# A change to a kernel

A Trainium2 kernel in raw Bass. Each change is traced through the code before it is run; then its result is given, and at the end why.

## The inputs

From the reference program:

~~~python
D_MODEL = 2048
BATCH = 1
SEQ = 512
DEPTH = 1
DEC_BATCH = 8
DEC_SEQ = 4
PAST_LEN = 4096
PAGE_SIZE = 128
HEAD_DIM = 128
N_META = 16
H_ATT = D_MODEL // 256
H_CONV = D_MODEL // 512
H_MLSTM = D_MODEL // 512
D_ATT = H_ATT * HEAD_DIM
D_CONV = H_CONV * HEAD_DIM
D_MLSTM = H_MLSTM * HEAD_DIM
D_MIX = D_ATT + D_CONV + D_MLSTM
CONV_WIDTH = 3
D_FF = 4 * D_MODEL
Q_BLOCK = 128
CHUNK = 128
D_IN = 3 * D_ATT + 3 * D_CONV + 4 * D_MLSTM + 2 * H_MLSTM
ALPHA = (2 * DEPTH) ** 0.25
BETA_INIT = (8 * DEPTH) ** -0.25
SB_SCALE = HEAD_DIM ** -0.5
SB_BIAS_INIT = -6.0
MLSTM_K_SCALE = HEAD_DIM ** -0.5
LN_EPS = 1e-5
RMS_EPS = 1e-6
kernel_name = 'hymba_sb_conv_mlstm_step'
_drawn_inputs = setup_inputs
def setup_inputs(seed: int = 0) -> dict:
    key = jax.random.key(seed)
    ks = jax.random.split(key, 23)
    f32 = jnp.float32
    n_pages = PAST_LEN // PAGE_SIZE
    n_phys = (DEC_BATCH * n_pages * 5) // 4
    def nrm(k, shape, scale=1.0):
        return jax.random.normal(k, shape, f32) * scale
    page_table = jax.random.permutation(ks[4], n_phys)[: DEC_BATCH * n_pages]
    page_table = page_table.reshape(DEC_BATCH, n_pages).astype(jnp.int32)
    return {
        'x_prompt': nrm(ks[0], (BATCH, SEQ, D_MODEL)),
        'x_sample': nrm(ks[1], (DEC_BATCH, DEC_SEQ, D_MODEL)),
        'cache_k': nrm(ks[2], (DEPTH, n_phys, PAGE_SIZE, H_ATT, HEAD_DIM)),
        'cache_v': nrm(ks[3], (DEPTH, n_phys, PAGE_SIZE, H_ATT, HEAD_DIM)),
        'page_table': page_table,
        'state_conv': nrm(ks[5], (DEPTH, DEC_BATCH, CONV_WIDTH - 1, D_CONV)),
        'state_C': nrm(ks[6], (DEPTH, DEC_BATCH, H_MLSTM, HEAD_DIM, HEAD_DIM), 0.1),
        'state_n': nrm(ks[7], (DEPTH, DEC_BATCH, H_MLSTM, HEAD_DIM), 0.1),
        'state_m': nrm(ks[8], (DEPTH, DEC_BATCH, H_MLSTM)),
        'meta_tokens': nrm(ks[9], (N_META, D_MODEL)),
        'w_in': nrm(ks[10], (DEPTH, D_MODEL, D_IN), D_MODEL ** -0.5),
        'sb_bias': SB_BIAS_INIT + nrm(ks[22], (DEPTH, H_ATT), 0.1),
        'conv_w': nrm(ks[11], (DEPTH, CONV_WIDTH, D_CONV), CONV_WIDTH ** -0.5),
        'b_i': nrm(ks[12], (DEPTH, H_MLSTM), 0.1),
        'b_f': 3.0 + nrm(ks[13], (DEPTH, H_MLSTM), 0.5),
        'g_mix': 1.0 + nrm(ks[14], (DEPTH, D_MIX), 0.05),
        'w_out': nrm(ks[15], (DEPTH, D_MIX, D_MODEL), BETA_INIT * D_MIX ** -0.5),
        'ln1_g': 1.0 + nrm(ks[16], (DEPTH, D_MODEL), 0.05),
        'ln1_b': nrm(ks[17], (DEPTH, D_MODEL), 0.02),
        'w_up': nrm(ks[18], (DEPTH, D_MODEL, D_FF), D_MODEL ** -0.5),
        'w_down': nrm(ks[19], (DEPTH, D_FF, D_MODEL), BETA_INIT * D_FF ** -0.5),
        'ln2_g': 1.0 + nrm(ks[20], (DEPTH, D_MODEL), 0.05),
        'ln2_b': nrm(ks[21], (DEPTH, D_MODEL), 0.02),
    }
def setup_inputs(seed=0):
    import zlib
    import numpy as np
    out = dict(_drawn_inputs(seed))
    spreads = {}
    factors = {'ln1_b': 2.687, 'ln2_b': 2.772}
    for name, (base, spread) in spreads.items():
        noise = np.random.default_rng([zlib.crc32(name.encode()), seed]).standard_normal(out[name].shape)
        drawn = base * np.exp(spread * noise) if base else spread * noise
        out[name] = __import__('jax').numpy.asarray(drawn.astype(out[name].dtype))
    for name, factor in factors.items():
        out[name] = (out[name] * factor).astype(out[name].dtype)
    return out
~~~

## The kernel

This version passes the check below. Parts that the changes do not touch are left out, as marked.

~~~python
from contextlib import ExitStack
import concourse.bass as bass
from concourse import mybir
F32 = mybir.dt.float32
F32R = mybir.dt.float32r
I32 = mybir.dt.int32
ALU = mybir.AluOpType
ACT = mybir.ActivationFunctionType
P = 128
D = 2048
KT = D // P
NMETA, SEQ = 16, 512
TP = NMETA + SEQ
NB, NQ = 8, 4
NS = NB * NQ
T = TP + NS
HALF = T // 2
NTT = 5
TAIL = T - 4 * P
TT = [(t * P, P if t < 4 else TAIL) for t in range(NTT)]
HA, HC, HM = 8, 4, 4
HD = 128
NPAGE, PAGE = 32, 128
DFF = 4 * D
SCALE = HD ** -0.5
ALPHA = 2 ** 0.25
RMS_EPS, LN_EPS = 1e-6, 1e-5
LOW = -1e30
U_ATT, U_CONV, U_ML = 1, 1 + 3 * HA, 1 + 3 * HA + 3 * HC
# ... lines 30 to 33 left out
    def __init__(self, eng, sem, base=0):
        self.eng, self.sem, self.base, self.n = eng, sem, base, 0
# ... lines 36 to 39 left out
    def restart(self, base):
        self.base, self.n = base, 0
def flat(ap):
    return ap.rearrange("p a b -> p (a b)")
def two(ap):
    return ap.rearrange("p (a b) -> p a b", a=2)
def every_partition(ap, n):
    return bass.AP(ap.tensor, ap.offset, [[0, P], [1, n]])
def phase_mix(nc, dram, keep):
    ident, ones, hT, qs, tn_dram = keep["ident"], keep["ones"], keep["hT"], keep["qs"], dram["tn_dram"]
    with ExitStack() as ctx:
        def sb(name, shape, dt=F32):
            return ctx.enter_context(nc.sbuf_tensor("mix_" + name, shape, dt))
        def sem(name):
            return ctx.enter_context(nc.semaphore("mix_" + name))
        def ps(name, shape):
            return ctx.enter_context(nc.psum_tensor("mix_" + name, shape, F32))
        xh, xl = sb("xh", [P, KT, T], F32R), sb("xl", [P, KT, T], F32R)
        raw = [sb(f"raw{i}", [P, KT, P]) for i in range(2)]
        wh = [sb(f"wh{i}", [P, KT, P], F32R) for i in range(2)]
        wl = [sb(f"wl{i}", [P, KT, P], F32R) for i in range(2)]
# ... lines 61 to 95 left out
        G = [ps(f"G{i}", [P, 2, 512]) for i in range(2)]
# ... lines 97 to 100 left out
        raw_full = [sem(f"raw_full{i}") for i in range(2)]
        hi_done, lo_done, unit_done, evac_done = sem("hi_done"), sem("lo_done"), sem("unit_done"), sem("evac_done")
        consts, small_in, masks = sem("consts"), sem("small_in"), sem("masks")
# ... lines 104 to 185 left out
            def unit(u, parity, first=False):
                pe.wait_ge(lo_done, u + 1)
                if not first:
                    pe.wait_ge(evac_done, u - 1)
                for half in range(2):
                    cols = slice(half * HALF, (half + 1) * HALF)
                    out = G[parity][:, half, 0:HALF]
                    for k in range(KT):
                        mm(out, wh[parity][:, k, :], xh[:, k, cols], start=(k == 0), stop=False)
                        mm(out, wh[parity][:, k, :], xl[:, k, cols], start=False, stop=False)
                        last = mm(out, wl[parity][:, k, :], xh[:, k, cols], start=False, stop=(k == KT - 1))
                last.then_inc(unit_done, 1)
# ... lines 198 to 361 left out
        def _(ac):
            A = nc.scalar.activation
# ... lines 364 to 370 left out
            def split(u, parity, uses, first=False):
                ac.wait_ge(raw_full[parity], uses)
                if not first:
                    ac.wait_ge(unit_done, u - 1)
                A(wh[parity][:, :, :], raw[parity][:, :, :], ACT.Copy).then_inc(hi_done, 1)
# ... lines 376 to 496 left out
        def _(dv):
# ... lines 498 to 506 left out
            def split(u, parity):
                dv.wait_ge(hi_done, u + 1)
                V.tensor_tensor(wl[parity][:, :, :], raw[parity][:, :, :], wh[parity][:, :, :].bitcast(F32),
                                ALU.subtract).then_inc(lo_done, 1)
# ... lines 511 to 632 left out
            def mlstm_head(m, last_head):
# ... lines 634 to 677 left out
                for k in range(NTT):
                    kr = NMETA if k == 4 else P
                    ins = V.tensor_scalar(vw[0:kr, k, :], kvn[0:kr, 0, k, :], ecol[0:kr, k, 0:1], None, ALU.mult)
# ... lines 681 to 694 left out
                for b in range(NB):
                    ins = V.tensor_scalar(vw[0:TAIL, b, :], kvn[0:TAIL, 0, 4, :], ecol[0:TAIL, 4, 1 + b:2 + b], None, ALU.mult)
# ... lines 697 to 703 left out
                for b in range(NB):
                    last = NQ * b + NQ - 1
                    ins = V.scalar_tensor_tensor(c0[:, b, :], c0[:, b, :], sbc[:, last:last + 1],
# ... lines 707 to 710 left out
            base = step.base + step.n
# ... lines 712 to 717 left out
        def _(po):
            G_ = nc.gpsimd
            step = Chain(po, pool)
            def select(ap, op, base, pattern, fill):
                return G_.affine_select(out=ap, in_=ap, compare_op=op, fill=fill, base=base, pattern=pattern,
                                        channel_multiplier=1)
# ... lines 724 to 743 left out
            step(G_.affine_select(out=mask_le[:, :], in_=mask_le[:, :], compare_op=ALU.is_ge, fill=0.0, base=0,
                                  pattern=[[1, P]], channel_multiplier=-1))
# ... lines 746 to 748 left out
            step(G_.affine_select(out=same, in_=same, compare_op=ALU.is_ge, fill=0.0, base=NQ - 1,
                                  pattern=[[NQ, TAIL // NQ], [0, NQ]], channel_multiplier=-1))
            step(G_.memset(mask_tail[0:NMETA, 512:TP], 1.0))
            step(G_.tensor_copy(mask_tail_le[:, :], mask_tail[:, 512:T]))
            step(G_.affine_select(out=mask_tail_le[:, :], in_=mask_tail_le[:, :], compare_op=ALU.is_ge, fill=0.0, base=0,
                                  pattern=[[1, TAIL]], channel_multiplier=-1))
            step(select(mask_tail[:, 512:T], ALU.is_gt, 0, [[-1, TAIL]], 0.0))
            step(G_.affine_select(out=mask_tail[:, 0:512], in_=mask_tail[:, 0:512], compare_op=ALU.is_ge, fill=0.0,
                                  base=NMETA - 1, pattern=[[0, 512]], channel_multiplier=-1))
            po.sem_inc(masks, 1)
            po.sem_inc(kv_free, 1)
# ... lines 760 to 763 left out
            with po.Fori(0, HA) as h:
# ... lines 765 to 775 left out
                po.sem_inc(kv_free, 1)
            po.wait_ge(tn_done, HA)
# ... lines 778 to 801 left out
def phase_decode(nc, dram, keep):
    ident, ones, hT, qs = keep["ident"], keep["ones"], keep["hT"], keep["qs"]
# ... lines 804 to 807 left out
    with ExitStack() as ctx:
        def sb(name, shape, dt=F32):
            return ctx.enter_context(nc.sbuf_tensor("dec_" + name, shape, dt))
        def sem(name):
            return ctx.enter_context(nc.semaphore("dec_" + name))
        def ps(name, shape):
            return ctx.enter_context(nc.psum_tensor("dec_" + name, shape, F32))
# ... lines 815 to 821 left out
        o_sb = sb("o_sb", [P, 2 * HD])
        pages = sb("pages", [1, NB * NPAGE], I32)
        brow = sb("brow", [P, 1])
        tnrow = sb("tnrow", [1, NB, HA, NQ])
        mrow = sb("mrow", [1, NJ, 4, 2, NQ])
# ... lines 827 to 851 stand in the diff
            def load_k(b, s):
                if not (isinstance(b, int) and b == 0 and s < 2):
                    sp.wait_ge(kt_done, 8 * b + s - 1)
                for quarter in range(4):
# ... lines 856 to 874 left out
                    load_k(b, s)
                    load_v(b - 1, s)
            for s in range(STEPS):
                load_v(NB - 1, s)
# ... lines 879 to 884 stand in the diff
            def queries(b):
                for g in range(2):
                    for quarter in range(4):
                        for db in range(4):
                            c = 8 * quarter + NQ * g
                            ins = G_.tensor_copy(qd[32 * quarter:32 * (quarter + 1), :, g, db, c:c + NQ],
# ... lines 891 to 896 stand in the diff
        @block.vector
        def _(dv):
# ... lines 899 to 905 stand in the diff
            ins.then_inc(bias_row_done, 1)
            dv.wait_ge(consts, 1)
            def k_transpose(b, s):
                dv.wait_ge(k_in[s % 2], 64 * (4 * b + s // 2 + 1))
                if not (isinstance(b, int) and b == 0 and s < 2):
                    dv.wait_ge(qk_done, 8 * b + s - 1)
                V.transpose(flat(kT[s % 2][:, :, :, :, :].rearrange("p r h b i -> p r (h b i)")), flat(k_nat[s % 2][:, :, :]))\
                    .then_inc(kt_done, 1)
            def stick(b):
# ... lines 915 to 921 left out
                for w in (2, 1, 0):
                    ins = V.tensor_tensor(mrow[:, :, w, :, :], mrow[:, :, w + 1, :, :], total[:, :, w + 1, :, :], ALU.mult)
                    if w:
                        step(ins)
                ins.then_inc(m_done, 1)
# ... lines 927 to 932 left out
            def add_output(b):
                dv.wait_ge(oT_ps, b + 1)
                for g in range(2):
                    src = X7[:, g * P:(g + 1) * P].rearrange("p (j c) -> p j c", j=NJ)[:, :, NQ * g:NQ * (g + 1)]
# ... lines 937 to 944 stand in the diff
                step.restart(D_B * b)
                for s in range(STEPS):
# ... lines 947 to 952 stand in the diff
            A = nc.scalar.activation
            ac.wait_ge(bias_ps, 1)
            A(brow[:, :], X6[:, P:P + 1], ACT.Copy).then_inc(bias_done, 1)
            ac.wait_ge(bias_done, 1)
            def probabilities(b):
                ac.wait_ge(qk_done, 8 * b + 8)
                A(prob[:, :].rearrange("p (a n) -> p a n", a=2), S[:, :, :], ACT.Sigmoid, bias=brow[:, 0:1], scale=SCALE)\
                    .then_inc(p_done, 1)
                ac.wait_ge(aT_ps, b + 1)
                for n, x in enumerate((X6, X7)):
                    ins = A(aT[:, 4 * n:4 * n + 4, :, :, :].rearrange("p s j w c -> p (s j w c)"), x[:, :], ACT.Copy)
                ins.then_inc(aT_done, 1)
# ... lines 965 to 970 stand in the diff
                probabilities(b)
            output(NB - 1)
        @block.tensor
        def _(pe):
            mm, tr = nc.tensor.matmul, nc.tensor.transpose
            def scores(b, s):
                pe.wait_ge(kt_done, 8 * b + s + 1)
                if s == 0:
                    pe.wait_ge(q_done, b + 1)
# ... lines 980 to 993 left out
            def join(b):
                pe.wait_ge(t_done, b + 1)
                mm(X6[0:1, 0:P], left[:, 1024:1025], ident[:, :], start=True, stop=True).then_inc(t_ps, 1)
# ... lines 997 to 1004 left out
            def out_transpose(b):
                pe.wait_ge(o_copied, b + 1)
                for g in range(2):
                    last = tr(X7[:, g * P:(g + 1) * P], o_sb[:, g * HD:(g + 1) * HD], ident[:, :])
                last.then_inc(oT_ps, 1)
                pe.wait_ge(o_added, b + 1)
            pe.wait_ge(bias_row_done, 1)
            mm(X6[:, P:P + 1], bias_row[:, :, :, :, :].rearrange("a j w g q -> a (j w g q)"), ones[0:1, 0:1], start=True, stop=True)\
                .then_inc(bias_ps, 1)
# ... lines 1014 to 1019 stand in the diff
                    scores(b, s)
# ... lines 1021 to 1028 stand in the diff
        mm(out, w_hi[wk], x_hi[:, xk, cols], start=(n == 0), stop=False)
# ... lines 1030 to 1035 stand in the diff
    y = hT
    with ExitStack() as ctx:
        def sb(name, shape, dt=F32):
            return ctx.enter_context(nc.sbuf_tensor("out_" + name, shape, dt))
# ... lines 1040 to 1062 stand in the diff
        def _(sp):
            w_out = dram["w_out"][0].rearrange("(k p) n -> p k n", p=P)
            def load(u, parity):
                sp.dma_start(raw[parity][:, :, :], w_out[:, :, bass.ds(u * P, P)]).then_inc(raw_full[parity], 16)
                sp.dma_start(xr[parity][:, :, :], dram["x_scratch"][:, :, bass.ds(u, 1), :].rearrange("c p a t -> p (c a) t"))\
# ... lines 1068 to 1070 left out
            with nc.allow_non_contiguous_dma("three vectors of the width"):
                for n, name in enumerate(("g_mix", "ln1_g", "ln1_b")):
                    sp.dma_start(vecs[:, n, :], dram[name][0].rearrange("(k p) -> p k", p=P)).then_inc(small_in, 16)
            with sp.Fori(1, KT // 2) as i:
                for s in range(2):
                    u = 2 * i + s
                    sp.wait_ge(lo_done, u - 1)
# ... lines 1078 to 1097 stand in the diff
                    ins = G_.tensor_copy(total[:, :], y[:, 0, :])
                else:
                    po.wait_ge(total_done, n)
                    ins = G_.tensor_tensor(total[:, :], total[:, :], y[:, n, :], ALU.add)
                ins.then_inc(total_done, 1)
# ... lines 1103 to 1145 stand in the diff
            def split(u, parity, fills, first):
                ac.wait_ge(raw_full[parity], 16 * fills)
# ... lines 1148 to 1165 stand in the diff
            for s in range(2):
                split(KT + s, s, KT // 2 + 1, False)
            ac.wait_ge(mean_ps, 1)
# ... lines 1169 to 1178 stand in the diff
                ac.wait_ge(t_done, k + 1)
                A(y[:, k, :], y[:, k, :], ACT.Identity, scale=vecs[:, 1, k:k + 1], bias=vecs[:, 2, k:k + 1]).then_inc(x1_done, 1)
                ac.wait_ge(x1_done, k + 1)
                A(mh[:, k, :], y[:, k, :], ACT.Copy).then_inc(x1h_done, 1)
        @block.vector
        def _(dv):
            V = nc.vector
            step = Chain(dv, dve)
            def split(u, parity):
# ... lines 1188 to 1207 stand in the diff
                dv.wait_ge(unit_done, u + 1)
                out = y[:, bass.ds(u, 1), :].rearrange("p a (c n) -> p (a c) n", c=2)
                step(V.scalar_tensor_tensor(out, two(xr[parity][:, 0, :]), ALPHA, G[parity][:, :, 0:HALF], ALU.mult, ALU.add))
                V.scalar_tensor_tensor(out, two(xr[parity][:, 1, :]), ALPHA, out, ALU.mult, ALU.add).then_inc(y_done, 1)
            residual(0, 0, 1)
            split(2, 0)
# ... lines 1214 to 1231 stand in the diff
            for k in range(KT):
                V.tensor_tensor(y[:, k, :], y[:, k, :], rs[:, :], ALU.mult).then_inc(t_done, 1)
                if k >= 2:
                    dv.wait_ge(x1h_done, k - 1)
                    V.tensor_tensor(ml[:, k - 2, :], y[:, k - 2, :], mh[:, k - 2, :].bitcast(F32), ALU.subtract).then_inc(x1l_done, 1)
            for k in (KT - 2, KT - 1):
                dv.wait_ge(x1h_done, k + 1)
                V.tensor_tensor(ml[:, k, :], y[:, k, :], mh[:, k, :].bitcast(F32), ALU.subtract).then_inc(x1l_done, 1)
def phase_ff(nc, dram, keep, big):
    mh, ml, raw, wh, wl = (big[x] for x in ("mh", "ml", "raw", "wh", "wl"))
    y = keep["hT"]
    FB = 4
    NBLK = DFF // (FB * P)
    NCOL = D // (FB * P)
    UB = FB + NCOL
    with ExitStack() as ctx:
        def sem(name):
            return ctx.enter_context(nc.semaphore("ff_" + name))
# ... lines 1250 to 1256 stand in the diff
        block = ctx.enter_context(nc.Block())
        HALVES = [slice(0, HALF), slice(HALF, T)]
        @block.sync
        def _(sp):
# ... lines 1261 to 1268 stand in the diff
            def load_down(u, parity, b, n):
# ... lines 1270 to 1277 stand in the diff
                for j in range(NCOL):
                    load_down(FB + UB * b + FB + j, j % 2, b, j)
            for j in range(NCOL):
                load_down(FB + UB * (NBLK - 1) + j, j % 2, NBLK - 1, j)
# ... lines 1282 to 1286 left out
        def _(pe):
            mm = nc.tensor.matmul
            def up(u, t, parity, first):
                pe.wait_ge(lo_done, u + 1)
                if not first:
                    pe.wait_ge(relu_done, t - 1)
                for c, cols in enumerate(HALVES):
                    last = product(mm, G[parity][:, c, 0:HALF], [wh[parity][:, k, :] for k in range(KT)],
                                   [wl[parity][:, k, :] for k in range(KT)], mh, ml, [(k, k) for k in range(KT)], cols)
                last.then_inc(up_ps, 1)
            def down(u, b, parity, j, ub, first):
                pe.wait_ge(lo_done, u + 1)
                if j == 0:
                    pe.wait_ge(ul_done, FB * b + FB)
                for n in range(FB):
                    if not (first and j == 0 and n < 2):
                        pe.wait_ge(y_done, KT * b + FB * j + n - 1)
                    w, v = ([x[parity][:, FB * k + n, :] for k in range(FB)] for x in (wh, wl))
# ... lines 1305 to 1312 stand in the diff
                    for j in range(FB):
                        up(u0 + j, FB * (b + 1) + j, j % 2, False)
                    u0 = u0 + FB
                for j in range(NCOL):
                    down(u0 + j, b, j % 2, j, ub, first)
            body(0, 0, True, False)
            with pe.Fori(0, (NBLK - 2) // 2) as i:
                for s in range(2):
                    body(2 * i + 1 + s, 1 - s, False, False)
            body(NBLK - 1, 1, False, True)
# ... lines 1323 to 1330 stand in the diff
            def relu(t, j, first=False):
                ac.wait_ge(up_ps, t + 1)
                if not first:
                    ac.wait_ge(ul_done, t - 1)
                A(two(u2[j % 2][:, :]), G[j % 2][:, :, 0:HALF], ACT.Relu).then_inc(relu_done, 1)
            def high(t, j, ub):
                ac.wait_ge(u2_done, t + 1)
                A(uh[ub][:, j, :], u2[j % 2][:, :], ACT.Copy).then_inc(uh_done, 1)
# ... lines 1339 to 1349 stand in the diff
                            relu(FB - 2 + j, FB - 2 + j)
                            split(u0 + j, j, f0 + 1)
                            high(FB - 2 + j, FB - 2 + j, 0)
                        else:
                            split(u0 + j, j, f0 + 1, downs=KT * b - FB * (1 - j))
# ... lines 1355 to 1358 left out
                for j in range(NCOL):
                    if j < 2:
                        relu(FB * b + 2 * FB - 2 + j, FB - 2 + j)
                        split(u0 + FB + j, j, f0 + 3)
                        high(FB * b + 2 * FB - 2 + j, FB - 2 + j, 1 - ub)
                    else:
                        split(u0 + FB + j, j % 2, f0 + 4, downs=KT * b + FB * (j - 1))
            ff_block(0, 0, True)
            with ac.Fori(0, (NBLK - 2) // 2) as i:
# ... lines 1368 to 1374 stand in the diff
        def _(dv):
            V = nc.vector
            def split(u, parity):
                dv.wait_ge(hi_done, u + 1)
                V.tensor_tensor(wl[parity][:, :, :], raw[parity][:, :, :], wh[parity][:, :, :].bitcast(F32), ALU.subtract)\
                    .then_inc(lo_done, 1)
# ... lines 1381 to 1383 left out
            def low(t, j, ub):
                dv.wait_ge(uh_done, t + 1)
                V.tensor_tensor(ul[ub][:, j, :], u2[j % 2][:, :], uh[ub][:, j, :].bitcast(F32), ALU.subtract).then_inc(ul_done, 1)
            def add(b, n):
# ... lines 1388 to 1391 left out
                V.tensor_tensor(out, out, G[2 + n % 2][:, :, 0:HALF], ALU.add).then_inc(y_done, 1)
            dv.sem_inc(lo_done, 2)
# ... lines 1394 to 1399 left out
            def ff_block(b, ub, first):
                u0, t0 = FB + UB * b, FB * b + FB
# ... lines 1402 to 1439 left out
def phase_end(nc, dram, keep):
    ident, y = keep["ident"], keep["hT"]
    with ExitStack() as ctx:
        def sb(name, shape):
            return ctx.enter_context(nc.sbuf_tensor("end_" + name, shape, F32))
        def sem(name):
            return ctx.enter_context(nc.semaphore("end_" + name))
# ... lines 1447 to 1450 left out
        eps = sb("eps", [P, 1])
        X = [ctx.enter_context(nc.psum_tensor(f"end_X{i}", [P, 4, 512], F32)) for i in range(2)]
        small_in, consts, y_ps, moments, sd_done, scale_done, norm_done, gain_done, out_ready, dve = (sem(x) for x in (
# ... lines 1454 to 1457 left out
        def _(sp):
            sp.dma_start(gain[:, :], every_partition(dram["ln2_g"], D)).then_inc(small_in, 16)
            sp.dma_start(offset[:, :], every_partition(dram["ln2_b"], D)).then_inc(small_in, 16)
# ... lines 1461 to 1482 left out
        def _(dv):
# ... lines 1484 to 1490 left out
            dv.wait_ge(small_in, 32)
            for t, (t0, r) in enumerate(TT):
                s = t % 2
                dv.wait_ge(y_ps, t + 1)
                for k in range(4):
                    ins = V.bn_stats(stats[0:r, k, :], X[s][0:r, k, :])
                step(ins)
                V.bn_aggr(mv[0:r, s, 0:2], stats[0:r, :, :].rearrange("p a b -> p (a b)")).then_inc(moments, 1)
                dv.wait_ge(sd_done, t + 1)
# ... lines 1500 to 1506 left out
        def _(ac):
            A = nc.scalar.activation
            ac.wait_ge(consts, 1)
            for t, (t0, r) in enumerate(TT):
                s = t % 2
                ac.wait_ge(moments, t + 1)
                A(mv[0:r, s, 2:3], mv[0:r, s, 1:2], ACT.Sqrt, bias=eps[0:r, 0:1]).then_inc(sd_done, 1)
# ... lines 1514 to 1516 left out
                A(out[s][0:r, :].rearrange("p (a b) -> p a b", a=4), X[s][0:r, :, :], ACT.Identity,
                  scale=mv[0:r, s, 2:3], bias=mv[0:r, s, 3:4]).then_inc(norm_done, 1)
        @block.gpsimd
        def _(po):
            nc.gpsimd.memset(eps[:, :], LN_EPS).then_inc(consts, 1)
            po.wait_ge(small_in, 32)
            for t, (t0, r) in enumerate(TT):
                o = out[t % 2][0:r, :]
                po.wait_ge(gain_done, t + 1)
                nc.gpsimd.tensor_tensor(o, o, offset[0:r, :], ALU.add).then_inc(out_ready, 1)
def phase_mlp(nc, dram, keep):
    with ExitStack() as ctx:
# ... lines 1529 to 1534 stand in the diff
_INS = ["x_prompt", "x_sample", "cache_k", "cache_v", "page_table", "state_conv", "state_C", "state_n", "state_m",
        "meta_tokens", "w_in", "sb_bias", "conv_w", "b_i", "b_f", "g_mix", "w_out", "ln1_g", "ln1_b", "w_up", "w_down",
        "ln2_g", "ln2_b"]
_OUTS = [("y_prompt", (1, SEQ, D)), ("y_sample", (NB, NQ, D)),
         ("k_prompt", (1, 1, TP, HA, HD)), ("v_prompt", (1, 1, TP, HA, HD)), ("conv_prompt", (1, 1, 2, HC * HD)),
         ("C_prompt", (1, 1, HM, HD, HD)), ("n_prompt", (1, 1, HM, HD)), ("m_prompt", (1, 1, HM)),
         ("k_sample", (1, NB, NQ, HA, HD)), ("v_sample", (1, NB, NQ, HA, HD)), ("conv_sample", (1, NB, 2, HC * HD)),
         ("C_sample", (1, NB, HM, HD, HD)), ("n_sample", (1, NB, HM, HD)), ("m_sample", (1, NB, HM))]
def program(nc, dram):
    with ExitStack() as ctx:
        def sb(name, shape):
            return ctx.enter_context(nc.sbuf_tensor(name, shape, F32))
        keep = {
            "ident": sb("ident", [P, P]), "ones": sb("ones", [P, P]),
            "hT": sb("hT", [P, KT, T]),
# ... lines 1550 to 1554 left out
def kernel(**inputs):
# ... lines 1556 to 1559 left out
    arrays, dram = {}, {}
    for name in _INS:
        a = np.ascontiguousarray(inputs[name])
        arrays["in_" + name] = a
        dram[name] = nc.dram_tensor("in_" + name, a.shape, mybir.dt.from_np(a.dtype), kind="ExternalInput").ap()
    for name, shape in _OUTS:
        dram[name] = nc.dram_tensor("out_" + name, shape, F32, kind="ExternalOutput").ap()
    dram["x_scratch"] = nc.dram_tensor("x_scratch", (2, P, KT, T), F32, kind="Internal").ap()
    dram["tn_dram"] = nc.dram_tensor("tn_scratch", (NS, HA), F32, kind="Internal").ap()
# ... lines 1569 to 1571 left out
~~~

## The check

Each version is built for the chip and then run in the instruction-level simulator with its race detector on. The run must end, and the outputs must be finite and agree with the reference within bounds. A version can fail by a data race, a semaphore race, a deadlock, NaN or inf, wrong values, a read of memory that it has not written, or a refusal by the build. The simulator fills memory that was never written with NaN and refuses most reads of bytes that still belong to an earlier tile. The race detector takes semaphore waits and drains, with what follows from them, as order. Queue order serves between TensorE's matmuls and transposes, except in the row-tile case below; on another engine it does not order a compute instruction's write after an earlier compute instruction's read, whatever the distance. It also counts as data races, when nothing orders them, two engines on one PSUM bank and 32-partition quadrant, reads included; two matmuls from different row tiles of one tiling mode into one bank and quadrant; and two Pool instructions in which different Q7 cores both read or both write the same 16 partitions, the cores being counted from each operand's start partition. A wait on an engine's compute instruction covers its earlier compute instructions. Most reads of SBUF or PSUM bytes last written under another tensor's name are refused, padding included.

## Change 1, to the kernel above

~~~diff
--- before.py
+++ after.py
@@ -827,25 +827,37 @@
         bias8 = sb("bias8", [1, HA])
         bias_row = sb("bias_row", [1, NJ, 4, 2, NQ])
         mcol = sb("mcol", [P, 1])
+        sq = [sb(f"sq{i}", [P, T]) for i in range(4)]
+        sd, rs = sb("sd", [P, T]), sb("rs", [P, T])
+        pick = sb("pick", [P, 63])
+        spread = sb("spread", [P, KT, P])
+        g_mix = sb("g_mix", [P, KT])
+        eps = sb("eps", [P, 1])
+        R, R2 = ps("R", [P, 2, 512]), ps("R2", [P, 512])
         S = ps("S", [P, 2, 512])
         O = ps("O", [P, 512])
         X6, X7 = ps("X6", [P, 512]), ps("X7", [P, 512])
         k_in = [sem(f"k_in{i}") for i in range(2)]
         v_in = [sem(f"v_in{i}") for i in range(2)]
         (small_in, consts, kt_done, qk_done, av_done, q_done, p_done, t_done, t_ps, m_done, m_ps, a_done, aT_ps, aT_done,
-         o_copied, oT_ps, o_added, dve, bias_ps, bias_done, bias_row_done) = (sem(x) for x in (
+         o_copied, oT_ps, o_added, dve, bias_ps, bias_done, bias_row_done, g_in, pages_in, norm_consts, sq_done, sq_ps, sd_done, rs_done,
+         bc_ps, hn_done) = (sem(x) for x in (
              "small_in consts kt_done qk_done av_done q_done p_done t_done t_ps m_done m_ps a_done aT_ps aT_done "
-             "o_copied oT_ps o_added dve bias_ps bias_done bias_row_done").split())
+             "o_copied oT_ps o_added dve bias_ps bias_done bias_row_done "
+             "g_in pages_in norm_consts sq_done sq_ps sd_done rs_done bc_ps hn_done").split())
+        SPREAD = (R[:, 0, :], R[:, 1, :], R2)
         block = ctx.enter_context(nc.Block())
         @block.sync
         def _(sp):
-            sp.dma_start(pages[:, :], dram["page_table"].rearrange("(a b) n -> a (b n)", a=1)).then_inc(small_in, 16)
+            sp.dma_start(pages[:, :], dram["page_table"].rearrange("(a b) n -> a (b n)", a=1)).then_inc(pages_in, 16)
             sp.dma_start(bias8[:, :], dram["sb_bias"]).then_inc(small_in, 16)
+            with nc.allow_non_contiguous_dma("a vector of the width"):
+                sp.dma_start(g_mix[:, :], dram["g_mix"][0].rearrange("(k p) -> p k", p=P)).then_inc(g_in, 16)
             with nc.allow_non_contiguous_dma("256 words"):
                 for b in range(NB):
                     sp.dma_start(tnrow[:, b, :, :], dram["tn_dram"][NQ * b:NQ * (b + 1), :].rearrange("(a q) h -> a h q", a=1))\
                         .then_inc(small_in, 16)
-            sp.wait_ge(small_in, 16 * (2 + NB))
+            sp.wait_ge(pages_in, 16)
             def page(b, s, quarter):
                 n = b * NPAGE + 8 * quarter + s
                 return bass.ds(sp.value_load(pages[0:1, bass.ds(n, 1)], min_val=0, max_val=dram["cache_k"].shape[1] - 1), 1)
@@ -879,6 +891,7 @@
         @block.gpsimd
         def _(po):
             G_ = nc.gpsimd
+            G_.memset(eps[:, :], RMS_EPS)
             G_.memset(left[:, 0:1], 1.0)
             G_.memset(qd[:, :, :, :, :], 0.0).then_inc(consts, 1)
             po.wait_ge(consts, 1)
@@ -891,6 +904,14 @@
                                                  qs[32 * db:32 * (db + 1), g:HA:2, bass.ds(NQ * b, NQ)])
                 ins.then_inc(q_done, 1)
             queries(0)
+            po.wait_ge(q_done, 1)
+            G_.memset(pick[:, :], 0.0).then_inc(norm_consts, 1)
+            G_.memset(spread[:, :, :], 0.0).then_inc(norm_consts, 1)
+            po.wait_ge(norm_consts, 2)
+            G_.memset(pick[:, 31:32], 1.0).then_inc(norm_consts, 1)
+            G_.affine_select(out=spread[:, :, :].rearrange("p (i j) c -> p i j c", j=4),
+                             in_=spread[:, :, :].rearrange("p (i j) c -> p i j c", j=4), compare_op=ALU.not_equal, fill=1.0,
+                             base=0, pattern=[[-1, 4], [-32, 4], [0, P]], channel_multiplier=1).then_inc(norm_consts, 1)
             with po.Fori(1, NB) as b:
                 po.wait_ge(qk_done, 8 * b)
                 queries(b)
@@ -899,7 +920,7 @@
             V = nc.vector
             step = Chain(dv, dve)
             V.memset(O[:, :], 0.0)
-            dv.wait_ge(small_in, 16 * (2 + NB))
+            dv.wait_ge(small_in, 16 * (1 + NB))
             for w in range(4):
                 for q in range(NQ):
                     ins = V.tensor_copy(bias_row[:, :, w, :, q], bias8[:, :].rearrange("a (j g) -> a j g", g=2))
@@ -937,8 +958,17 @@
                     out = hT[:, g:HA:2, bass.ds(TP + NQ * b, NQ)]
                     ins = V.tensor_tensor(out, out, src, ALU.add)
                 ins.then_inc(o_added, 1)
+            def head_norm(i):
+                h, c = divmod(i, 2)
+                end = TP if h < HA and c else (c + 1) * HALF
+                x = hT[:, h, c * HALF:end]
+                dv.wait_ge(bc_ps, i + 1)
+                V.scalar_tensor_tensor(x, x, g_mix[:, h:h + 1], SPREAD[i % 3][:, 0:end - c * HALF], ALU.mult, ALU.mult)\
+                    .then_inc(hn_done, 1)
             for s in range(STEPS):
                 k_transpose(0, s)
+            dv.wait_ge(sd_done, 1)
+            V.reciprocal(rs[:, :], sd[:, :]).then_inc(rs_done, 1)
             stick(0)
             assert step.n == D_B
             with dv.Fori(1, NB) as b:
@@ -947,6 +977,9 @@
                     k_transpose(b, s)
                 add_output(b - 1)
                 stick(b)
+            dv.wait_ge(g_in, 16)
+            for i in range(2 * KT):
+                head_norm(i)
             add_output(NB - 1)
         @block.scalar
         def _(ac):
@@ -965,6 +998,12 @@
             def output(b):
                 ac.wait_ge(av_done, 8 * b + 8)
                 A(o_sb[:, :], O[:, 0:2 * HD], ACT.Copy).then_inc(o_copied, 1)
+            for h in range(KT):
+                if h >= 4:
+                    ac.wait_ge(sq_ps, h // 4)
+                A(sq[h % 4][:, :], hT[:, h, :], ACT.Square).then_inc(sq_done, 1)
+            ac.wait_ge(sq_ps, KT // 4)
+            A(two(sd[:, :]), R[:, :, 0:HALF], ACT.Sqrt, scale=1.0 / HD, bias=eps[:, 0:1]).then_inc(sd_done, 1)
             probabilities(0)
             with ac.Fori(1, NB) as b:
                 output(b - 1)
@@ -1014,6 +1053,15 @@
             pe.wait_ge(bias_done, 1)
             for s in range(STEPS):
                 scores(0, s)
+                if s % 2 == 1:
+                    i = s // 2
+                    pe.wait_ge(norm_consts, 4)
+                    pe.wait_ge(sq_done, 4 * i + 4)
+                    for c in range(2):
+                        for j in range(4):
+                            last = mm(R[32 * j:32 * (j + 1), c, 0:HALF], pick[:, 31 - i:63 - i], sq[j][:, c * HALF:(c + 1) * HALF],
+                                      start=(i == 0), stop=(i == 3))
+                    last.then_inc(sq_ps, 1)
             join(0)
             with pe.Fori(1, NB) as b:
                 for s in range(STEPS):
@@ -1021,8 +1069,14 @@
                     weigh(b - 1, s)
                 out_transpose(b - 1)
                 join(b)
+            pe.wait_ge(rs_done, 1)
             for s in range(STEPS):
                 weigh(NB - 1, s)
+                for i in range(4 * s, 4 * s + 4):
+                    if i >= 3:
+                        pe.wait_ge(hn_done, i - 2)
+                    mm(SPREAD[i % 3][:, 0:HALF], spread[:, i // 2, :], rs[:, i % 2 * HALF:(i % 2 + 1) * HALF], start=True, stop=True)\
+                        .then_inc(bc_ps, 1)
             out_transpose(NB - 1)
 def product(mm, out, w_hi, w_lo, x_hi, x_lo, tiles, cols):
     for n, (wk, xk) in enumerate(tiles):
@@ -1030,6 +1084,17 @@
         mm(out, w_hi[wk], x_lo[:, xk, cols], start=False, stop=False)
         last = mm(out, w_lo[wk], x_hi[:, xk, cols], start=False, stop=(n == len(tiles) - 1))
     return last
+def product_as_ready(pe, mm, ready, tiles, units, x_hi, x_lo):
+    for n, k in enumerate(tiles):
+        pe.wait_ge(ready, n + 1)
+        for G, w_hi, w_lo in units:
+            for c in range(2):
+                out, cols = G[:, c, 0:HALF], slice(c * HALF, (c + 1) * HALF)
+                mm(out, w_hi[:, k, :], x_hi[:, k, cols], start=(n == 0), stop=False)
+                mm(out, w_hi[:, k, :], x_lo[:, k, cols], start=False, stop=False)
+                last = mm(out, w_lo[:, k, :], x_hi[:, k, cols], start=False, stop=(n == len(tiles) - 1))
+    return last
+HEADS = [*range(HA, KT), *range(HA)]
 def phase_out(nc, dram, keep, big):
     ones, hT = keep["ones"], keep["hT"]
     mh, ml, raw, wh, wl = (big[x] for x in ("mh", "ml", "raw", "wh", "wl"))
@@ -1040,23 +1105,22 @@
         def sem(name):
             return ctx.enter_context(nc.semaphore("out_" + name))
         xr = [sb(f"xr{i}", [P, 2, T]) for i in range(2)]
-        sq = [sb(f"sq{i}", [P, T]) for i in range(2)]
+        sq = [sb(f"sq{i}", [P, T]) for i in range(4)]
+        sq_s, sd_s, rs_s = (sb(x, [P, HA, NS]) for x in ("sq_s", "sd_s", "rs_s"))
         total, shift = sb("total", [P, T]), sb("shift", [P, T])
         rs = sb("rs", [P, T])
-        pick = sb("pick", [P, 2 * KT - 1])
-        spread = sb("spread", [KT, KT, P])
         vecs = sb("vecs", [P, 3, KT])
         eps = sb("eps", [P, 2])
-        G = [ctx.enter_context(nc.psum_tensor(f"out_G{i}", [P, 2, 512], F32)) for i in range(4)]
+        G = big["G"]
         R = G[3]
         raw_full = [sem(f"raw_full{i}") for i in range(2)]
         xr_in = [sem(f"xr_in{i}") for i in range(2)]
         (hi_done, lo_done, unit_done, evac_done, y_done, consts, small_in, sq_done, sq_ps, sd_done, rs_done, bc_ps, hn_done,
          hh_done, hl_done, total_done, mean_ps, shift_done, c_done, c2_done, c2_ps, var_ps, sd1_done, rs1_done, t_done,
-         x1_done, x1h_done, x1l_done, dve) = (sem(x) for x in (
+         x1_done, x1h_done, x1l_done, pair_done, dve) = (sem(x) for x in (
              "hi_done lo_done unit_done evac_done y_done consts small_in sq_done sq_ps sd_done rs_done bc_ps hn_done "
              "hh_done hl_done total_done mean_ps shift_done c_done c2_done c2_ps var_ps sd1_done rs1_done t_done "
-             "x1_done x1h_done x1l_done dve").split())
+             "x1_done x1h_done x1l_done pair_done dve").split())
         block = ctx.enter_context(nc.Block())
         HALVES = [slice(0, HALF), slice(HALF, T)]
         @block.sync
@@ -1078,20 +1142,16 @@
                     sp.wait_ge(y_done, u - 1)
                     load(u, s)
             w_up = dram["w_up"][0].rearrange("(k p) n -> p k n", p=P)
+            for n in range(4):
+                sp.wait_ge(lo_done, KT + n - 1)
+                sp.dma_start(raw[n % 2][:, :, :], w_up[:, :, n * P:(n + 1) * P]).then_inc(raw_full[n % 2], 16)
             for s in range(2):
-                sp.wait_ge(lo_done, KT + s - 1)
-                sp.dma_start(raw[s][:, :, :], w_up[:, :, s * P:(s + 1) * P]).then_inc(raw_full[s], 16)
+                sp.wait_ge(raw_full[s], 16 * (KT // 2 + 2))
         @block.gpsimd
         def _(po):
             G_ = nc.gpsimd
             G_.memset(eps[:, 0:1], RMS_EPS)
-            G_.memset(eps[:, 1:2], LN_EPS)
-            G_.memset(pick[:, :], 0.0).then_inc(consts, 1)
-            G_.memset(spread[:, :, :], 0.0).then_inc(consts, 1)
-            po.wait_ge(consts, 2)
-            G_.memset(pick[:, KT - 1:KT], 1.0).then_inc(consts, 1)
-            G_.affine_select(out=spread[:, :, :], in_=spread[:, :, :], compare_op=ALU.not_equal, fill=1.0, base=0,
-                             pattern=[[-1, KT], [0, P]], channel_multiplier=1).then_inc(consts, 1)
+            G_.memset(eps[:, 1:2], LN_EPS).then_inc(consts, 1)
             for n in range(KT):
                 po.wait_ge(y_done, n + 1)
                 if n == 0:
@@ -1103,43 +1163,34 @@
         @block.tensor
         def _(pe):
             mm = nc.tensor.matmul
-            pe.wait_ge(consts, 4)
-            for h in range(KT):
-                pe.wait_ge(sq_done, h + 1)
-                for c, cols in enumerate(HALVES):
-                    last = mm(R[0:KT, c, 0:HALF], pick[:, KT - 1 - h:2 * KT - 1 - h], sq[h % 2][:, cols],
-                              start=(h == 0), stop=(h == KT - 1))
-                last.then_inc(sq_ps, 1)
-            pe.wait_ge(rs_done, 1)
-            for h in range(KT):
-                if h >= 2:
-                    pe.wait_ge(hn_done, h - 1)
-                for c, cols in enumerate(HALVES):
-                    last = mm(G[h % 2][:, c, 0:HALF], spread[:, h, :], rs[0:KT, cols], start=True, stop=True)
-                last.then_inc(bc_ps, 1)
-            pe.wait_ge(hl_done, KT)
-            def unit(u, parity, first):
+            pe.wait_ge(sq_done, 1)
+            mm(R[:, 0, 0:HA * NS], ones[:, :], flat(sq_s[:, :, :]), start=True, stop=True).then_inc(sq_ps, 1)
+            def unit(u, parity):
                 pe.wait_ge(lo_done, u + 1)
-                if not first:
+                if not (isinstance(u, int) and u < 2):
                     pe.wait_ge(y_done, u - 1)
                 for c, cols in enumerate(HALVES):
                     last = product(mm, G[parity][:, c, 0:HALF], [wh[parity][:, k, :] for k in range(KT)],
                                    [wl[parity][:, k, :] for k in range(KT)], mh, ml, [(k, k) for k in range(KT)], cols)
                 last.then_inc(unit_done, 1)
-            unit(0, 0, True)
-            unit(1, 1, True)
+            pe.wait_ge(lo_done, 1)
+            product_as_ready(pe, mm, hl_done, HEADS, [(G[0], wh[0], wl[0])], mh, ml).then_inc(unit_done, 1)
+            unit(1, 1)
             with pe.Fori(1, KT // 2) as i:
                 for s in range(2):
-                    unit(2 * i + s, s, False)
+                    unit(2 * i + s, s)
             pe.wait_ge(total_done, KT)
             for c, cols in enumerate(HALVES):
                 last = mm(R[:, c, 0:HALF], ones[:, :], total[:, cols], start=True, stop=True)
             last.then_inc(mean_ps, 1)
-            for k in range(KT):
-                pe.wait_ge(c2_done, k + 1)
+            for n in range(KT // 2):
+                pe.wait_ge(pair_done, n + 1)
                 for c, cols in enumerate(HALVES):
-                    last = mm(G[2][:, c, 0:HALF], ones[:, :], sq[k % 2][:, cols], start=(k == 0), stop=(k == KT - 1))
+                    last = mm(G[2][:, c, 0:HALF], ones[:, :], sq[2 * n % 4][:, cols], start=(n == 0), stop=(n == KT // 2 - 1))
                 last.then_inc(c2_ps, 1)
+            pe.wait_ge(lo_done, KT + 2)
+            pe.wait_ge(y_done, KT)
+            product_as_ready(pe, mm, x1l_done, range(KT), [(G[i], wh[i], wl[i]) for i in range(2)], mh, ml)
         @block.scalar
         def _(ac):
             A = nc.scalar.activation
@@ -1148,18 +1199,21 @@
                 if not first:
                     ac.wait_ge(unit_done, u - 1)
                 A(wh[parity][:, :, :], raw[parity][:, :, :], ACT.Copy).then_inc(hi_done, 1)
+            def high(h):
+                A(mh[:, h, :], hT[:, h, :], ACT.Copy).then_inc(hh_done, 1)
+            ac.wait_ge(consts, 1)
+            A(sq_s[:, :, :], hT[:, 0:HA, TP:T], ACT.Square).then_inc(sq_done, 1)
+            for h in range(HA, HA + 4):
+                high(h)
+            ac.wait_ge(sq_ps, 1)
+            A(flat(sd_s[:, :, :]), R[:, 0, 0:HA * NS], ACT.Sqrt, scale=1.0 / HD, bias=eps[:, 0:1]).then_inc(sd_done, 1)
             split(0, 0, 1, True)
+            for h in range(HA + 4, KT):
+                high(h)
+            ac.wait_ge(hn_done, 1)
+            for h in range(HA):
+                high(h)
             split(1, 1, 1, True)
-            ac.wait_ge(consts, 4)
-            for h in range(KT):
-                if h >= 2:
-                    ac.wait_ge(sq_ps, h - 1)
-                A(sq[h % 2][:, :], hT[:, h, :], ACT.Square).then_inc(sq_done, 1)
-            ac.wait_ge(sq_ps, KT)
-            A(two(shift[0:KT, :]), R[0:KT, :, 0:HALF], ACT.Sqrt, scale=1.0 / HD, bias=eps[0:KT, 0:1]).then_inc(sd_done, 1)
-            for h in range(KT):
-                ac.wait_ge(hn_done, h + 1)
-                A(mh[:, h, :], hT[:, h, :], ACT.Copy).then_inc(hh_done, 1)
             with ac.Fori(1, KT // 2) as i:
                 for s in range(2):
                     split(2 * i + s, s, i + 1, False)
@@ -1169,10 +1223,10 @@
             A(two(shift[:, :]), R[:, :, 0:HALF], ACT.Copy, scale=-1.0 / D).then_inc(shift_done, 1)
             for k in range(KT):
                 ac.wait_ge(c_done, k + 1)
-                if k >= 2:
-                    ac.wait_ge(c2_ps, k - 1)
-                A(sq[k % 2][:, :], y[:, k, :], ACT.Square).then_inc(c2_done, 1)
-            ac.wait_ge(c2_ps, KT)
+                if k >= 4:
+                    ac.wait_ge(c2_ps, k // 2 - 1)
+                A(sq[k % 4][:, :], y[:, k, :], ACT.Square).then_inc(c2_done, 1)
+            ac.wait_ge(c2_ps, KT // 2)
             A(two(total[:, :]), G[2][:, :, 0:HALF], ACT.Sqrt, scale=1.0 / D, bias=eps[:, 1:2]).then_inc(sd1_done, 1)
             ac.wait_ge(small_in, 48)
             for k in range(KT):
@@ -1188,20 +1242,22 @@
                 dv.wait_ge(hi_done, u + 1)
                 V.tensor_tensor(wl[parity][:, :, :], raw[parity][:, :, :], wh[parity][:, :, :].bitcast(F32), ALU.subtract)\
                     .then_inc(lo_done, 1)
+            def low(n):
+                dv.wait_ge(hh_done, n + 1)
+                V.tensor_tensor(ml[:, HEADS[n], :], hT[:, HEADS[n], :], mh[:, HEADS[n], :].bitcast(F32), ALU.subtract)\
+                    .then_inc(hl_done, 1)
+            dv.wait_ge(sd_done, 1)
+            step(V.reciprocal(rs_s[:, :, :], sd_s[:, :, :]))
+            dv.wait_ge(small_in, 48)
+            for h in range(HA):
+                ins = V.scalar_tensor_tensor(hT[:, h, TP:T], hT[:, h, TP:T], vecs[:, 0, h:h + 1], rs_s[:, h, :], ALU.mult, ALU.mult)
+            ins.then_inc(hn_done, 1)
+            for n in range(4):
+                low(n)
             split(0, 0)
+            for n in range(4, KT):
+                low(n)
             split(1, 1)
-            dv.wait_ge(sd_done, 1)
-            V.reciprocal(rs[0:KT, :], shift[0:KT, :]).then_inc(rs_done, 1)
-            dv.wait_ge(small_in, 48)
-            for h in range(KT):
-                dv.wait_ge(bc_ps, h + 1)
-                V.scalar_tensor_tensor(two(hT[:, h, :]), two(hT[:, h, :]), vecs[:, 0, h:h + 1], G[h % 2][:, :, 0:HALF],
-                                       ALU.mult, ALU.mult).then_inc(hn_done, 1)
-                if h >= 1:
-                    dv.wait_ge(hh_done, h)
-                    V.tensor_tensor(ml[:, h - 1, :], hT[:, h - 1, :], mh[:, h - 1, :].bitcast(F32), ALU.subtract).then_inc(hl_done, 1)
-            dv.wait_ge(hh_done, KT)
-            V.tensor_tensor(ml[:, KT - 1, :], hT[:, KT - 1, :], mh[:, KT - 1, :].bitcast(F32), ALU.subtract).then_inc(hl_done, 1)
             dv.wait_ge(hl_done, KT)
             def residual(u, parity, fills):
                 dv.wait_ge(xr_in[parity], 16 * fills)
@@ -1214,18 +1270,22 @@
             residual(1, 1, 1)
             split(3, 1)
             with dv.Fori(1, KT // 2 - 1) as i:
-                step.restart(2 * i)
+                step.restart(2 * i + 1)
                 for s in range(2):
                     residual(2 * i + s, s, i + 1)
                     split(2 * i + s + 2, s)
-            step.restart(KT - 2)
+            step.restart(KT - 1)
             for s in range(2):
                 residual(KT - 2 + s, s, KT // 2)
                 split(KT + s, s)
             dv.wait_ge(shift_done, 1)
-            for k in range(KT):
-                V.tensor_tensor(y[:, k, :], y[:, k, :], shift[:, :], ALU.add).then_inc(c_done, 1)
-            dv.wait_ge(c2_done, KT)
+            for k in range(KT + 2):
+                if k < KT:
+                    V.tensor_tensor(y[:, k, :], y[:, k, :], shift[:, :], ALU.add).then_inc(c_done, 1)
+                if k % 2 == 1 and k >= 3:
+                    n = k // 2 - 1
+                    dv.wait_ge(c2_done, 2 * n + 2)
+                    V.tensor_tensor(sq[2 * n % 4][:, :], sq[2 * n % 4][:, :], sq[2 * n % 4 + 1][:, :], ALU.add).then_inc(pair_done, 1)
             dv.wait_ge(sd1_done, 1)
             V.reciprocal(rs[:, :], total[:, :]).then_inc(rs1_done, 1)
             dv.wait_ge(rs1_done, 1)
@@ -1250,7 +1310,7 @@
         uh = [ctx.enter_context(nc.sbuf_tensor(f"ff_uh{i}", [P, FB, T], F32R)) for i in range(2)]
         ul = [ctx.enter_context(nc.sbuf_tensor(f"ff_ul{i}", [P, FB, T], F32R)) for i in range(2)]
         u2 = [ctx.enter_context(nc.sbuf_tensor(f"ff_u2{i}", [P, T], F32)) for i in range(2)]
-        G = [ctx.enter_context(nc.psum_tensor(f"ff_G{i}", [P, 2, 512], F32)) for i in range(4)]
+        G = big["G"]
         raw_full = [sem(f"raw_full{i}") for i in range(2)]
         (hi_done, lo_done, up_ps, relu_done, u2_done, uh_done, ul_done, down_ps, y_done, scaled) = (sem(x) for x in (
             "hi_done lo_done up_ps relu_done u2_done uh_done ul_done down_ps y_done scaled".split()))
@@ -1261,8 +1321,7 @@
             w_up = dram["w_up"][0].rearrange("(k p) n -> p k n", p=P)
             w_down = dram["w_down"][0].rearrange("(b k p) n -> p (b k) n", p=P, k=FB)
             def wait(u):
-                if not (isinstance(u, int) and u < 4):
-                    sp.wait_ge(lo_done, u - 1)
+                sp.wait_ge(lo_done, u - 1)
             def load_up(u, parity, tile):
                 wait(u)
                 sp.dma_start(raw[parity][:, :, :], w_up[:, :, bass.ds(tile * P, P)]).then_inc(raw_full[parity], 16)
@@ -1270,8 +1329,6 @@
                 wait(u)
                 sp.dma_start(raw[parity][:, :, :].rearrange("p (k n) c -> p k (n c)", k=FB),
                              w_down[:, bass.ds(b * FB, FB), n * FB * P:(n + 1) * FB * P]).then_inc(raw_full[parity], 16)
-            for j in range(2, FB):
-                load_up(j, j % 2, j)
             with sp.Fori(0, NBLK - 1) as b:
                 for j in range(FB):
                     load_up(FB + UB * b + j, j % 2, (b + 1) * FB + j)
@@ -1305,8 +1362,9 @@
                     for c, cols in enumerate(HALVES):
                         last = product(mm, G[2 + n % 2][:, c, 0:HALF], w, v, uh[ub], ul[ub], [(k, k) for k in range(FB)], cols)
                     last.then_inc(down_ps, 1)
-            for j in range(FB):
-                up(j, j, j % 2, j < 2)
+            pe.sem_inc(up_ps, 2)
+            for j in range(2, FB):
+                up(j, j, j % 2, False)
             def body(b, ub, first, last_block):
                 u0 = FB + UB * b
                 if not last_block:
@@ -1323,8 +1381,9 @@
         @block.scalar
         def _(ac):
             A = nc.scalar.activation
-            def split(u, parity, fills, downs=None):
-                ac.wait_ge(raw_full[parity], 16 * fills)
+            def split(u, parity, fills=0, downs=None):
+                if not (isinstance(fills, int) and fills == 0):
+                    ac.wait_ge(raw_full[parity], 16 * fills)
                 if downs is not None:
                     ac.wait_ge(down_ps, downs)
                 A(wh[parity][:, :, :], raw[parity][:, :, :], ACT.Copy).then_inc(hi_done, 1)
@@ -1339,11 +1398,11 @@
             ac.sem_inc(hi_done, 2)
             for j in range(2, FB):
                 relu(j - 2, j - 2, True)
-                split(j, j % 2, 1)
+                split(j, j % 2)
                 high(j - 2, j - 2, 0)
             def ff_block(b, ub, first):
                 u0 = FB + UB * b
-                f0 = FB // 2 - 1 + (UB // 2) * b
+                f0 = (UB // 2) * b
                 for j in range(FB):
                     if j < 2:
                         if first:
@@ -1368,7 +1427,7 @@
                 for s in range(2):
                     ff_block(2 * i + 1 + s, 1 - s, False)
             b = NBLK - 1
-            u0, f0 = FB + UB * b, FB // 2 - 1 + (UB // 2) * b
+            u0, f0 = FB + UB * b, (UB // 2) * b
             for j in range(NCOL):
                 split(u0 + j, j % 2, f0 + 1 + j // 2, downs=(KT * b - FB * (1 - j)))
         @block.vector
@@ -1529,6 +1588,7 @@
         big = {n: ctx.enter_context(nc.sbuf_tensor("big_" + n, [P, KT, T], F32R)) for n in ("mh", "ml")}
         for n, dt in (("raw", F32), ("wh", F32R), ("wl", F32R)):
             big[n] = [ctx.enter_context(nc.sbuf_tensor(f"big_{n}{i}", [P, KT, P], dt)) for i in range(2)]
+        big["G"] = [ctx.enter_context(nc.psum_tensor(f"big_G{i}", [P, 2, 512], F32)) for i in range(4)]
         phase_out(nc, dram, keep, big)
         phase_ff(nc, dram, keep, big)
     phase_end(nc, dram, keep)
~~~

### Trace

1. The diff in order.
- Decode declarations: `sq` ×4, `sd`, `rs`, `pick`, `spread`, `g_mix`, `eps`, PSUM `R` (2 banks) and `R2` (1), and nine semaphores.
- Decode sync: `pages_in` split from `small_in`, and a `g_mix` load on `g_in`.
- Decode Pool: constants on `norm_consts`. Decode DVE: reciprocal and 32 `head_norm` calls. Decode ACT: squares and Sqrt. Decode PE: `pick` sums and `spread` broadcasts.
- `phase_out`: norm reduced to sample columns of 8 heads, `product_as_ready`, heads in `HEADS` order, paired squares, chain base +1, two more w_up tiles, first two up products done early.
- `phase_ff`: shared `big["G"]`, `up_ps` starts at 2, fill counts shifted. `phase_mlp`: allocates G.

2. PSUM space. Decode holds R 2, R2 1, S 2, O 1, X6 1, X7 1: eight banks. MLP holds four G of two banks, eight, and neither phase allocates its own any more. `phase_end` takes eight after the `with` ends. For SBUF, `phase_out` loses an 8192-byte `spread` and gains two `sq` (4480) and three small tensors (3072), so it shrinks. Decode grows by about 22 KiB; most of its allocations are in left-out lines, so the total cannot be formed.

3. Are the small DMAs still covered? `small_in` now carries `bias8` and eight `tnrow` pieces, and DVE waits 16*(1+8)=144. SP reads `pages` after `pages_in` 16. `g_mix` is read after `g_in` 16. Each wait takes the whole count, as the Trainium skill on DMA completion requires.

4. Pool constants. `pick` memset and `spread` memset bring `norm_consts` to 2, waited; the column write and the select bring it to 4. The select value is p − i − 32j, filled with 1 where zero, so `spread[32j+i, 4i+j, :]` is 1. `pick[:, 31-i:63-i]` has its one at column i: slices 31:63 for i=0 and 28:60 for i=3, inside 63. Thus the sum for head 4i+j lands on row 32j+i. The two maps agree.

5. Does `start=(i == 0)` for j=1 clear j=0's bits in the same bank? The PSUM page gives the zero region as bank × written quadrants; each j writes exactly its own quadrant. All four use K=128, one row tile. Groups are separate.

6. Square ring. ACT h=0..3 run freely; h=4 waits `sq_ps` 1, h=8 waits 2, h=12 waits 3. PE step s=1 waits `sq_done` 4, s=7 waits 16. ACT then waits `sq_ps` 4 and reads R. `eps` was written before `consts`, which Pool waited on before `norm_consts`, and PE waited `norm_consts` 4 before the sums. The Sqrt is therefore ordered behind it. Unpicked rows are zero sums, giving sqrt(eps) and a finite reciprocal.
The start-up has no cycle: DVE transposes need `qk_done` only, PE scores need `kt_done` and `q_done`, and ACT's probabilities come after the sums.

7. Can DVE alter hT while ACT squares it? `add_output(0)` sits after `dv.wait_ge(sd_done, 1)`, which covers every earlier ACT square. It also precedes PE's reuse of R, since PE waits `rs_done`. Closed.

8. Broadcast ring of three. i=0,1,2 go to R bank 0, R bank 1, R2. i=3 waits `hn_done` 1, and i=31 waits 29, freeing i=28, with 28%3 = 31%3 = 1. DVE waits `bc_ps` i+1. Columns: c=0 is 0:280; c=1 for h<8 is 280:528, for h≥8 280:560. `add_output(7)` writes 556:560 of h<8, disjoint from these. DVE reaches `head_norm` after `stick(7)`, whose PE half is in the loop, so PE's waits on `hn_done` can be met; the last `add_output` needs only the later `out_transpose(7)`.

9. `phase_out` start. ACT squares 8×32 sample columns after `consts`; PE writes R bank 0, 256 columns; ACT takes Sqrt; DVE takes the reciprocal through `step`. Eight in-place multiplies end with `hn_done` 1. ACT's order of `high` is 8..11, 12..15, then 0..7 after `hn_done`, exactly HEADS. DVE `low(n)` waits `hh_done` n+1 and PE waits `hl_done` n+1 for HEADS[n]. For n=8 DVE reads h=0, its own write ordered through ACT. Prompt columns of h<8 were normed in decode and sample ones here, so nothing is normed twice.
Deadlock between `split(0,0)` and the lows? Four highs precede ACT's split, and DVE needs just four; `split(1,1)` is last on both. None.

10. The chain: one reciprocal plus two residual steps make 3 at the loop; i=1 restarts at 3, i=6 at 13, and the tail at 15 = KT−1. The counts match.

11. Residual overwrites hT only after `hl_done` 16, covering ACT's reads. PE's unit for u=0,1 skips `y_done`; u=2 waits 1. G[0], G[1] had no earlier reader in this phase.

12. Paired squares: DVE k=3 waits `c2_done` 2 and makes pair 0 in sq[0]; k=5 waits 4 and uses sq[2], sq[3]; k=17 waits 16. ACT k=4 and 5 wait `c2_ps` 1, k=14 and 15 wait 6. DVE has issued four shifts before pair 0, so ACT k=4 has no circular need. sq[1] is free because PE's count follows `pair_done`. The removed `c2_done` KT wait survives as n=7's.

13. w_up loads n=0..3 wait `lo_done` 15,16,17,18; raw[0] for n=2 follows unit 16's split. Fill totals reach 10 per parity, and SP waits 160 on both. PE waits `lo_done` 18 and `y_done` 16 before G[0], G[1] are rewritten; `x1l_done` k+1 implies mh and ml of k. ACT's Sqrt reads G[2], a different bank.

14. Does the handover to ff hold? G[0], G[1] carry the name big_G. The printed kernel relies on the block boundary for mh, wh and wl, and the G results cross the same one. `up_ps` starts at 2, so relu t=0 and 1 pass; up(2) waits `lo_done` 3 and `relu_done` 1. Splits 2 and 3 read raw tiles 2 and 3, landed before SP ended. First ff load u=4 waits `lo_done` 3; its fill is 1 with f0=0; u=8 needs fill 3 of parity 0 (4,6,8). Block 15 asks 61 and 62, matching 4 fills per block. The j≥2 up branch is left out and takes the same f0.

15. Weighed: no race, cycle or index error follows from the printed lines. The riskiest new access is ACT's read of G[0] in ff, written by PE in the previous phase, closed by the block boundary; next is the R reuse, closed by `rs_done`. The unformed decode SBUF total remains the residual risk. The forecast is a pass.

Verdict before the run: it passes the check (chance of passing: 82 in 100).

### Result

The version passed the check.

## Why change 1 passed

A near version failed with a data race:

~~~text
RaceCondition: Serialization hazard (Pool instruction with Q7 core 0 writing SBUF partitions 32-47 then Pool instruction with Q7 core 2 writing SBUF partitions 32-47): the earlier instruction is Pool instruction #141 and engine Pool is only synchronized with Pool instructions through #117 when the current instruction issues; two Q7 cores both reading, or both writing, the same 16 SBUF partitions at the same time can corrupt data and hang the Pool engine (seen on trn2 hardware). Make the Pool engine wait for the earlier instruction's completion before it issues the current one.
Earlier instruction:
[cut]
~~~

From that version to this one:

~~~diff
--- before.py
+++ after.py
@@ -905,4 +905,5 @@
                 ins.then_inc(q_done, 1)
             queries(0)
+            po.wait_ge(q_done, 1)
             G_.memset(pick[:, :], 0.0).then_inc(norm_consts, 1)
             G_.memset(spread[:, :, :], 0.0).then_inc(norm_consts, 1)
~~~

The tightest place is on Pool. `queries(0)` issues 32 copies, and their output `qd[32 * quarter:32 * (quarter + 1), ...]` starts at partition 0, 32, 64 or 96. The Q7 cores are counted from that start, so for `quarter` 1, core 0 writes partitions 32-47. The `pick` memset starts at partition 0, so there core 2 writes 32-47. The passing version puts `po.wait_ge(q_done, 1)` between them. The last copy raises `q_done`, and a wait on a compute instruction covers its engine's earlier compute instructions.

The near version lacks only that wait. Its message names core 0 then core 2 writing partitions 32-47, with Pool synchronised through #117 when the later instruction issues. The pair is likely a `quarter` 1 copy (#141) followed by the `pick` memset, since the instruction listing is cut.

The deciding rule is that two Q7 cores must not both write the same 16 partitions unordered. It comes from the check's description and the message, which also says it was seen on trn2 hardware. The skill page on GPSIMD agrees that consecutive Pool instructions are no barrier between cores.

Later, `norm_consts` 2 orders the two memsets before the column write and the select. The simulator pass settles nothing about the chip.

The trace in hindsight. No step decided this risk. Step 4 opens the Pool constants at the `pick` memset and never looks at the copies before it, and step 1 omits the added `q_done` wait. Step 15 names as riskiest "ACT's read of G[0] in ff", while the near version broke on Pool.

Step 6 is false in "DVE transposes need `qk_done` only": `k_transpose` first waits `k_in[s % 2]`, for 64 at s=0. That wait is met by loads, so the absence of a cycle stands.

Step 14's "takes the same f0" rests on left-out lines and is a guess. The SBUF total left open in steps 2 and 15 is settled by the pass, as the kernel built. The recounted ring, chain and fill numbers hold.

To carry over. When Pool instructions are added after others whose operands start at a different partition, map each operand's Q7 cores from its own start partition and look for a completion wait or a drain between any two in which different cores both read, or both write, the same 16 partitions.
